# Four-layer mixer network with grouped expert routing and gated embeddings

A Trainium2 kernel in raw Bass, and a series of changes to it. Each change is traced through the code, then its result is given.

Weights stream by DMA through a ring of six `raw` slots; ScalarE copies each arrived slot into one of four `w_hi` buffers and VectorE writes the remainder into `w_lo`, so that TensorE can form a precise product from three matmuls. The semaphores `slot_full`, `hi_ready` and `lo_ready` hand a slot on in that order, and `weights_used`, raised once per slot by its last matmul, releases its buffers to later loads and splits. Each of the four layers runs a mixer, routes tokens to four expert groups while the embedding projection is computed, runs the experts in a runtime loop over the groups, and ends with a gated embedding step. Activations pass through PSUM banks, which ScalarE and VectorE empty under counted semaphores. The views of `work` and `emb` are reused from phase to phase under those same counts.

## The inputs

The reference program's inputs, by name, type and shape:

~~~text
x: float32 [1, 256, 1024]
p: float32 [4, 1, 256, 256]
a_w_in: float32 [2, 1024, 3072]
a_conv_w: float32 [2, 3, 1024]
a_w_out: float32 [2, 1024, 1024]
b_w_in: float32 [1, 1024, 6144]
b_w_out: float32 [1, 2048, 1024]
c_w_in: float32 [1, 1024, 6144]
c_ln_g: float32 [1, 3072]
c_ln_b: float32 [1, 3072]
c_w_s: float32 [1, 4, 128, 128]
c_b_s: float32 [1, 4, 128]
c_w_out: float32 [1, 3072, 1024]
router_w: float32 [1024, 16]
router_b: float32 [16]
moe_w_gate: float32 [4, 16, 1024, 512]
moe_w_up: float32 [4, 16, 1024, 512]
moe_w_down: float32 [4, 16, 512, 1024]
ln_g: float32 [4, 2, 1024]
ln_b: float32 [4, 2, 1024]
ple_w_proj: float32 [4, 256, 1024]
ple_w_gate: float32 [4, 1024, 1024]
ple_b_gate: float32 [4, 1024]
~~~

## The kernel

This version passes the check below. Parts that the changes do not touch are left out, as marked.

~~~python
import numpy as np
import concourse.bass as bass
from concourse import mybir
from contextlib import ExitStack
P = 128
D = 1024
SEQ = 256
T = SEQ // P
DEPTH = 4
KD = D // P
NB = 512
HEADS, DK, DV = 4, 256, 512
VD = HEADS * DV
SGU, SGROUPS = 3 * D, 4
SGD = SGU // SGROUPS
SVB = SGD // 2
NE, NG, EPG = 16, 4, 4
FE = D // 2
PLE = 256
NBLK = NG + 1
ALPHA = float((2 * DEPTH) ** 0.25)
LN_EPS = 1e-5
RING = 6
HIGH = 4
SLOT = 4 * NB
W_SLOTS_EXPERT = 6
W_SLOTS_GROUP = EPG * W_SLOTS_EXPERT
MIXER_SLOTS = {0: (2 * 3 * D // NB, 4), 1: (2 * (2 * D + 2 * VD) // NB, 2 * VD // NB),
# ... lines 29 to 63 left out
def build(nc, A, out):
    F = mybir.dt.float32
    FR = mybir.dt.float32r
    I32 = mybir.dt.int32
    ALU = mybir.AluOpType
    ACT = mybir.ActivationFunctionType
    X = mybir.AxisListType.X
    starts = slot_starts()
    ctx = ExitStack()
    with ctx:
        def sb(name, *shape, dt=F):
            return ctx.enter_context(nc.sbuf_tensor(name, [P, *shape], dt))
        def sem(name):
            return ctx.enter_context(nc.semaphore(name))
        WORK = 18432
        sb("arena", WORK + RING * SLOT + T * D)
        arena_at = nc.sbuf_base - 4 * (WORK + RING * SLOT + T * D)
        def arena(name, offset, *shape, dt=F):
            return nc.alloc_sbuf_tensor_at(name, [P, *shape], dt, offset=arena_at + 4 * offset)
# ... lines 83 to 126 left out
        psum = ctx.enter_context(nc.psum_tensor("psum", [P, 8, NB], F))
        def view(start, size, pattern, of=work, **dims):
            return of[:, start:start + size].rearrange(pattern, **dims)
        def pair(hi, lo, size, pattern, **dims):
            return [view(a, size, pattern, of=work_r, **dims) for a in (hi, lo)]
# ... lines 132 to 141 left out
        sT = view(16384, HEADS * 3 * P, "p (h n) -> p h n", h=HEADS)
        rot = view(17920, T * DK, "p (t a n) -> p t a n", t=T, a=2)
        oT = pair(0, 12288, VD // P * SEQ, "p (j n) -> p j n", j=VD // P)
        su = view(0, T * SGU, "p (t n) -> p t n", t=T)
        sv = view(6144, T * SGU, "p (t n) -> p t n", t=T)
        c_ln = view(12288, 2 * SGU, "p (a n) -> p a n", a=2)
        uvT = [view(12288, T * SGU, "p (j t n) -> p j t n", of=work_r, t=T, n=P),
               view(6144, T * SGU, "p (t j n) -> p j t n", of=work_r, t=T, n=P)]
        pick = view(0, T * NBLK * P, "p (t n) -> p t n", t=T)
        place = view(1280, NBLK * SEQ, "p (b n) -> p b n", of=work_r, b=NBLK)
        xg = pair(2560, 3584, KD * P, "p (j n) -> p j n", j=KD)
        y = pair(4608, 9728, NBLK * D, "p (b n) -> p b n", b=NBLK)
        hid = view(14848, 2 * FE, "p (a n) -> p a n", a=2)
        hT = pair(15872, 16896, 2 * FE, "p (a j n) -> p a j n", a=2, j=4)
        logitsT = view(2560, SEQ, "p n -> p n")
        cmp1, cmp2 = [view(a, T * NG * 16, "p (r i j) -> p r i j", i=4, j=4) for a in (2816, 2944)]
        ple = view(0, T * D, "p (t n) -> p t n", t=T)
        sgu_w = emb[:, 0, 0:512].rearrange("p (g s) -> p g s", g=SGROUPS)
        sgu_wT = emb[:, 0, 512:1024].rearrange("p (g s) -> p g s", g=SGROUPS)
        decay = emb[:, 0, :].rearrange("p (h n) -> p h n", h=HEADS)
        p_in = emb[:, 1, 0:T * PLE].rearrange("p (t n) -> p t n", t=T)
        pT = [emb_r[:, D + 512 * i:D + 512 * (i + 1)].rearrange("p (j n) -> p j n", j=2) for i in (1, 0)]
        s_const = sem("constants_loaded")
        s_x = [sem(f"x_loaded{t}") for t in range(T)]
        s_ident = sem("identity_loaded")
        hi_ready, lo_ready = sem("hi_ready"), sem("lo_ready")
        rw_zeroed, logitsT_in_psum, logitsT_ready = (sem("rw_zeroed"), sem("logitsT_in_psum"),
                                                     sem("logitsT_ready"))
        rw_hi_ready, rw_ready = sem("rw_hi_ready"), sem("rw_ready")
        xt_hi = sem("xt_hi")
        pt_hi, xg_hi, ht_hi, y_hi = sem("pt_hi"), sem("xg_hi"), sem("ht_hi"), sem("y_hi")
        oT_hi = sem("oT_hi")
        s_ones, comb_ready = sem("ones_set"), sem("comb_ready")
        slot_full = [sem(f"slot_full{i}") for i in range(RING)]
        weights_used = sem("weights_used")
        xt_in_psum, xt_ready = sem("xt_in_psum"), sem("xt_ready")
        x_tile_ready = sem("x_tile_ready")
        mix_done, mix_read = sem("mix_done"), sem("mix_read")
        dve_step = sem("dve_step")
        p_loaded, lnp_loaded, bg_loaded = sem("p_loaded"), sem("lnp_loaded"), sem("bg_loaded")
        pt_in_psum, pt_ready = sem("pt_in_psum"), sem("pt_ready")
        logits_done, score_ready = sem("logits_done"), sem("score_ready")
        emb_in_psum, emb_ready = sem("emb_in_psum"), sem("emb_ready")
        ghot_ready, rank_in_psum = sem("ghot_ready"), sem("rank_in_psum")
        flag_ready, pick_ready = sem("flag_ready"), sem("pick_ready")
        xg_in_psum, xg_ready = sem("xg_in_psum"), sem("xg_ready")
        cg_in_psum, cg_ready = sem("cg_in_psum"), sem("cg_ready")
        place_in_psum, y_banks_free = sem("place_in_psum"), sem("y_banks_free")
        sig_ready, silu_ready, h_ready = sem("sig_ready"), sem("silu_ready"), sem("h_ready")
        ht_in_psum, ht_ready = sem("ht_in_psum"), sem("ht_ready")
        ffn_done = sem("ffn_done")
        ple_done, ple_arg, ple_sig = sem("ple_done"), sem("ple_arg"), sem("ple_sig")
# ... lines 194 to 212 left out
        OV = ["full", "split_hi", "split_lo", "ht_hi", "y_hi", "used", "sig", "silu", "h", "ht_in_psum", "ht", "y_saved"]
        ov = [{n: sem(f"over_{n}{i}") for n in OV} for i in range(DEPTH)]
        N_CONST = 9
        block = ctx.enter_context(nc.Block())
        def wait_block(eng, L, b, t, tile0):
            if t == 0:
                eng.wait_ge(tile0, b + 1)
            else:
                eng.wait_ge(weights_used, starts[L][0] + 2 * (b + 1))
        def wait_rows(eng, L, t, tile0, count, end):
            if t == 0:
                eng.wait_ge(tile0, count)
            else:
                eng.wait_ge(weights_used, end)
        def group_jobs(q):
            return [(2 * q + i, t) for t in range(T) for i in range(2)]
        def expert_slots(L, i):
            return starts[L][2] + 2 * (i + 1)
        GATE_AT, UP_AT, LAST_AT = (0, 2, 5, 8), (1, 3, 6, 9), 11
        @block.sync
        def _(sp):
            def load(n, src):
                if n >= RING:
                    sp.wait_ge(weights_used, n - RING + 1)
                sp.dma_start(raw[:, n % RING, :], src).then_inc(slot_full[n % RING], 16)
            def load_columns(n, w, order):
                v = w.rearrange("(p j) n -> p j n", j=KD)
                for b in order:
                    for half in range(2):
                        if n >= RING:
                            sp.wait_ge(weights_used, n - RING + 1)
                        sp.dma_start(raw[:, n % RING, :].rearrange("p (j n) -> p j n", j=4),
                                     v[:, 4 * half:4 * half + 4, b * NB:(b + 1) * NB]
                                     ).then_inc(slot_full[n % RING], 16)
                        n += 1
                        if n == 2:
                            load_x(1)
                return n
            def load_x(t):
                sp.dma_start(x[:, t, :], A["x"][0, t * P:(t + 1) * P, :]).then_inc(s_x[t], 16)
            sp.dma_start(ident[:, :], A["identity"]).then_inc(s_ident, 16)
            load_x(0)
            for L in range(DEPTH):
# ... lines 256 to 277 left out
                with sp.Fori(0, NG) as g:
                    for i, (w, e) in enumerate(order):
                        for half in range(2):
                            k = n_exp + 2 * i + half
                            sp.wait_ge(weights_used, k - RING + 1 + W_SLOTS_GROUP * g)
                            sp.dma_start(raw[:, k % RING, :], w[g, e, :, half * SLOT:(half + 1) * SLOT]
                                         ).then_inc(slot_full[k % RING], 16)
                v = A["ple_w_gate"][L].rearrange("(p j) n -> p (j n)", j=KD)
                for i in range(4):
# ... lines 287 to 289 left out
                with sp.If(crowded > 0):
                    group = sp.value_load(flag[0:1, 0:1], min_val=1, max_val=NG)
                    sp.wait_ge(weights_used, n_gate)
                    sp.wait_ge(lo_ready, n_gate + 4)
                    for e in range(EPG):
                        if e:
# ... lines 296 to 305 left out
            for t in range(T):
                sp.wait_ge(x_tile_ready, 2 * (3 * DEPTH - 1) + t + 1)
                sp.dma_start(out[0, t * P:(t + 1) * P, :], x[:, t, :]).then_inc(s_out, 16)
            sp.wait_ge(s_out, 16 * T)
# ... lines 310 to 324 left out
            def load_norm(L, i):
                pool.dma_start(ln_par[:, 0, :], A["ln_g"][L, i].partition_broadcast(P)).then_inc(lnp_loaded, 16)
                pool.dma_start(ln_par[:, 1, :], A["ln_b"][L, i].partition_broadcast(P)).then_inc(lnp_loaded, 16)
# ... lines 328 to 348 left out
        def _(pe):
            mm = nc.tensor.matmul
            def quarters(n):
                return (w_hi[:, n % HIGH, :].rearrange("p (j n) -> p j n", j=4),
                        w_lo[:, n % RING, :].rearrange("p (j n) -> p j n", j=4))
            def slot(n):
                pe.wait_ge(lo_ready, n + 1)
                return quarters(n)
            def product(out, lhs, rhs, start, stop):
                mm(out, lhs[0], rhs[0], start=start, stop=False)
                mm(out, lhs[0], rhs[1], start=False, stop=False)
                return mm(out, lhs[1], rhs[0], start=False, stop=stop)
            def part(v, *at):
                return [a[at] for a in v]
            ALL = slice(None)
            def transpose4(bank, chunks):
                for i, c in enumerate(chunks):
                    last = nc.tensor.transpose(psum[:, bank, i * P:(i + 1) * P], c, ident[:, :])
                return last
            def transpose_tile(k, t):
                if k == 0:
                    pe.wait_ge(s_x[t], 16)
                else:
                    pe.wait_ge(x_tile_ready, 2 * (k - 1) + t + 1)
                v = x[:, t, :].rearrange("p (c j) -> p j c", j=KD)
                for q in range(2):
                    transpose4(4 + 2 * t + q, [v[:, 4 * q + i, :] for i in range(4)]).then_inc(xt_in_psum, 1)
            def turned_tile(k, t):
                pe.wait_ge(xt_ready, 4 * k + 2 * (t + 1))
            def turn_p(L):
                pe.wait_ge(p_loaded, 16 * (L + 1))
                for t in range(T):
                    v = p_in[:, t, :].rearrange("p (c j) -> p j c", j=2)
                    for j in range(2):
                        last = nc.tensor.transpose(psum[:, 2, j * SEQ + t * P:j * SEQ + (t + 1) * P],
                                                   v[:, j, :], ident[:, :])
                last.then_inc(pt_in_psum, 1)
            def project_slot(L, q, t, i):
# ... lines 387 to 396 left out
                if t == 1:
                    last.then_inc(weights_used, 1)
                elif half == 1:
                    last.then_inc(proj_in_psum[L], 1)
            def project_group(L, q):
                for t in range(T):
                    for i in range(4):
                        project_slot(L, q, t, i)
            def first_group(L):
# ... lines 406 to 414 left out
                turned_tile(3 * L, 1)
                pe.wait_ge(pt_ready, L + 1)
                if L % 3 == 2:
                    pe.wait_ge(sw_ready, 1)
                for i in range(4):
                    project_slot(L, 0, 1, i)
            def rows_slot(n, count, lhs, q, t, i, done):
# ... lines 422 to 427 left out
                if t == 1:
                    last.then_inc(weights_used, 1)
                elif s == count - 1:
                    last.then_inc(done, 1)
            xv = [a[:, :, :] for a in xT]
            def tiled(v):
                return [a.rearrange("p j (t n) -> p j t n", t=T) for a in v]
            def rows_group(n, count, lhs, q, t, done):
                for i in range(min(4, count)):
                    rows_slot(n, count, lhs, q, t, i, done)
            def last_group(L, n, count, lhs, q, first=0):
                for i in range(first, 4):
                    if i == 3:
                        transpose_tile(3 * L + 1, 0)
                    rows_slot(n, count, lhs, q, 1, i, mix_done)
# ... lines 443 to 472 left out
                def turn_qk(src):
                    for k in range(4 * src, 4 * src + 4):
                        t, q = k // 2 % 2, k % 2
                        pe.wait_ge(qk_ready, t + 1)
                        if k >= 4:
                            pe.wait_ge(mt_ready[L], k - 3)
                        c0 = src * D + q * NB
                        transpose4(4 + k % 4, [qk[:, t, c0 + i * P:c0 + (i + 1) * P] for i in range(4)]
                                   ).then_inc(mt_in_psum[L], 1)
# ... lines 482 to 501 left out
                def turn(k):
                    h, c = divmod(k, 2)
                    pe.wait_ge(o_ready, k + 1)
                    v = rg[:, c, h * DV:(h + 1) * DV].rearrange("p (c j) -> p j c", j=4)
                    transpose4(4 + k % 4, [v[:, i, :] for i in range(4)]).then_inc(oT_in_psum, 1)
# ... lines 507 to 549 left out
                def turn(m):
                    pe.wait_ge(uv_ready, (8, 12, 16)[m])
                    for k in range(4 * m, 4 * m + 4):
                        s, t = divmod(k, 2)
                        v = su[:, t, s * NB:(s + 1) * NB].rearrange("p (c j) -> p j c", j=4)
                        transpose4(4 + k % 4, [v[:, i, :] for i in range(4)]).then_inc(mt_in_psum[L], 1)
# ... lines 556 to 564 left out
                pe.wait_ge(proj_ready[L], 24)
                turn(0)
                for q in range(2):
                    pe.wait_ge(mt_ready[L], 4 * (q + 1))
                    rows_group(n, 12, uvT, q, 0, mix_done)
                    spatial(q + 2)
                    for i in range(4):
                        if i == 3:
                            turn(q + 1)
                        rows_slot(n, 12, uvT, q, 1, i, mix_done)
                pe.wait_ge(mt_ready[L], 12)
                rows_group(n, 12, uvT, 2, 0, mix_done)
                last_group(L, n, 12, uvT, 2)
            def route(L):
                def logits(t):
                    for i in range(2):
                        for j in range(KD):
                            last = mm(psum[:, 4, t * P:(t + 1) * P], rw_pad[:, j, :],
                                      xT[i][:, j, t * P:(t + 1) * P],
                                      start=i == 0 and j == 0, stop=i == 1 and j == KD - 1)
                    return last
                pe.wait_ge(rw_ready, 1)
                turned_tile(3 * L + 1, 0)
                logits(0)
                rows_group(starts[L][1], 1, tiled(pT), 0, 0, emb_in_psum)
                pe.wait_ge(mix_read, L + 1)
                rows_group(starts[L][1], 1, tiled(pT), 0, 1, emb_in_psum)
                transpose_tile(3 * L + 1, 1)
                turned_tile(3 * L + 1, 1)
                logits(1).then_inc(logitsT_in_psum, 1)
                pe.wait_ge(logitsT_ready, L + 1)
                for t in range(T):
                    last = mm(psum[:, 6, t * NE:(t + 1) * NE], logitsT[:, t * P:(t + 1) * P], fold[:, :],
                              start=True, stop=True)
                last.then_inc(logits_done, 1)
                mm(psum[:, 5, 0:8], ones[:, :], small[:, 24:32], start=True, stop=False)
                pe.wait_ge(ghot_ready, L + 1)
                mm(psum[:, 5, 4:8], ones[:, :], ghot[:, 0, :], start=False, stop=False)
                mm(psum[:, 5, 0:8], before[:, :], ghot[:, :, :], start=False, stop=True
                   ).then_inc(rank_in_psum, 1)
                mm(psum[:, 7, 0:4], ones[:, :], ghot[:, 0, :], start=True, stop=False)
                mm(psum[:, 7, 0:4], ones[:, :], ghot[:, 1, :], start=False, stop=True
                   ).then_inc(rank_in_psum, 1)
            def gather(block):
                for q in range(2):
                    for i in range(4):
                        for t in range(T):
                            v = x[:, t, :].rearrange("p (c j) -> p j c", j=KD)
                            last = mm(psum[:, q, i * P:(i + 1) * P], v[:, 4 * q + i, :],
                                      pick[:, t, bass.ts(block, P)], start=t == 0, stop=t == T - 1)
                    last.then_inc(xg_in_psum, 1)
            def wide(bank, w, half):
                for i in range(4):
                    last = product(psum[:, bank, :], part(xg, ALL, 4 * half + i), part(w, ALL, i),
                                   half == 0 and i == 0, half == 1 and i == 3)
                return last
            def turn_hidden(e):
                v = hid[:, e % 2, :].rearrange("p (c j) -> p j c", j=4)
                return transpose4(4, [v[:, i, :] for i in range(4)])
            def down(e, w, half):
                for i in range(2):
                    for c in range(2):
                        last = product(psum[:, 6 + c, :], part(hT, ALL, e % 2, 2 * half + i),
                                       part(w, ALL, 2 * i + c), e == 0 and half == 0 and i == 0,
                                       e == EPG - 1 and half == 1 and i == 1)
                return last
            def put_back(b, t, c, start, stop):
                for i in range(2):
                    last = mm(psum[:, 2 * t + c, :], place[:, b, t * P:(t + 1) * P],
                              y[i][:, b, c * NB:(c + 1) * NB], start=start and i == 0, stop=stop and i == 1)
                return last
            def experts(L):
# ... lines 637 to 657 left out
                with pe.Fori(0, NG) as g:
                    def take(i, half):
                        k = n0 + 2 * i + half
                        pe.wait_ge(lo_ready, k + 1 + W_SLOTS_GROUP * g)
                        return quarters(k)
                    def pass_wide(i, bank):
                        wide(bank, take(i, 0), 0).then_inc(weights_used, 1)
                        wide(bank, take(i, 1), 1).then_inc(weights_used, 1)
                    def pass_turn(e):
                        pe.wait_ge(h_ready, EPG * (NG * L) + e + 1 + EPG * g)
                        turn_hidden(e).then_inc(ht_in_psum, 1)
                    def pass_down(i, e, half):
                        if half == 0:
                            pe.wait_ge(ht_ready, EPG * NG * L + e + 1 + EPG * g)
                        if e == 0 and half == 0:
                            pe.wait_ge(y_banks_free, 11 * L + 3 + 2 * g)
                        down(e, take(i, half), half).then_inc(weights_used, 1)
                    pe.wait_ge(xg_ready, 10 * L + 2 + 2 * g)
                    pass_wide(0, 0)
# ... lines 677 to 697 left out
                def put_back_all(blocks):
                    for t in range(T):
                        for b in range(blocks):
                            if b == NG - 1:
                                pe.wait_ge(y_banks_free, 11 * (L + 1))
                            for c in range(2):
                                last = put_back(b, t, c, b == 0, b == blocks - 1)
                        last.then_inc(ffn_done, 1)
# ... lines 706 to 708 left out
                        def take(i):
                            k = W_SLOTS_EXPERT * e + i
                            pe.wait_ge(o["split_lo"], k + 1)
                            return (w_hi[:, k % HIGH, :].rearrange("p (j n) -> p j n", j=4),
                                    w_lo[:, k % RING, :].rearrange("p (j n) -> p j n", j=4))
# ... lines 714 to 736 left out
                experts(L)
                transpose_tile(3 * L + 2, 0)
                turned_tile(3 * L + 2, 0)
                for i in range(4):
                    if i == 3:
                        transpose_tile(3 * L + 2, 1)
                    rows_slot(starts[L][3], 4, tiled(xv), 0, 0, i, ple_done)
                turned_tile(3 * L + 2, 1)
                for i in range(4):
                    if i == 3 and L + 1 < DEPTH:
                        transpose_tile(3 * L + 3, 0)
                    rows_slot(starts[L][3], 4, tiled(xv), 0, 1, i, ple_done)
        @block.scalar
        def _(act):
            split = [0]
            def copy(dst, src, func=ACT.Copy):
                return nc.scalar.activation(dst, src, func)
            def quad(bank):
                return psum[:, bank, :].rearrange("p (j n) -> p j n", j=4)
            def split_slot(n, later=0, arrivals=0):
                act.wait_ge(slot_full[n % RING], 16 * (n // RING + 1) + arrivals)
                if n >= HIGH:
                    act.wait_ge(weights_used, n - HIGH + 1 + later)
                copy(w_hi[:, n % HIGH, :], raw[:, n % RING, :]).then_inc(hi_ready, 1)
            def split_behind(used):
                while split[0] < min(used + HIGH, starts[-1][3] + 4):
                    split_slot(split[0])
                    split[0] += 1
            def save_tile(k, t):
                for q in range(2):
                    act.wait_ge(xt_in_psum, 4 * k + 2 * t + q + 1)
                    copy(xT[0][:, 4 * q:4 * q + 4, t * P:(t + 1) * P], quad(4 + 2 * t + q)).then_inc(xt_hi, 1)
            def save_group(L, q, save):
                n = starts[L][0] + 4 * q
                split_behind(n)
                for b, t in group_jobs(q):
                    wait_block(act, L, b, t, proj_in_psum[L])
                    save(b, t, psum[:, 2 * t + b % 2, :]).then_inc(proj_ready[L], 1)
                    if t:
                        split_behind(n + 2 * (b % 2 + 1))
            def first_group(L, save):
                n = starts[L][0]
                split_behind(n)
                save_tile(3 * L, 1)
                act.wait_ge(pt_in_psum, L + 1)
                copy(pT[0], psum[:, 2, :].rearrange("p (j n) -> p j n", j=2)).then_inc(pt_hi, 1)
                if L % 3 == 2:
                    act.wait_ge(sw_in_psum, 1)
                    copy(sgu_wT, quad(3)).then_inc(sw_ready, 1)
                save_group(L, 0, save)
            def conv_mixer(L):
                n = starts[L][0]
                def save(b, t, bank):
                    b = (b + 2) % 6
                    return copy(bch[:, t, b * NB:(b + 1) * NB], bank)
                first_group(L, save)
                save_group(L, 1, save)
                split_behind(n + 8)
                for k in range(4):
                    act.wait_ge(mt_in_psum[L], k + 1)
                    t, q = divmod(k, 2)
                    copy(zT[:, 4 * q:4 * q + 4, 2 + t * P:2 + (t + 1) * P], quad(4 + k)).then_inc(mt_ready[L], 1)
                act.wait_ge(mt_ready[L], 4)
                act.wait_ge(pad_ready[L], 1)
                if L == 0:
                    act.wait_ge(s_const, 16 * N_CONST)
                for j in range(KD):
# ... lines 804 to 815 left out
                for k in range(4):
                    t, q = divmod(k, 2)
                    act.wait_ge(conv_ready[L], k + 1)
                    at = (slice(None), slice(4 * q, 4 * q + 4), bass.ts(t, P))
                    copy(gT[0][at], bT[at]).then_inc(conv_hi[L], 1)
            def retention_mixer(L):
                def save(b, t, bank):
                    if b < 4:
                        dst = qk[:, t, b * NB:(b + 1) * NB]
                    elif b < 8:
                        dst = rv[:, t, (b - 4) * NB:(b - 3) * NB]
                    else:
                        dst = rg[:, t, (b - 8) * NB:(b - 7) * NB]
                    return copy(dst, bank, ACT.Copy if b < 8 else ACT.Sigmoid)
                def save_qkT(src):
                    for k in range(4 * src, 4 * src + 4):
                        t, q = k // 2 % 2, k % 2
                        act.wait_ge(mt_in_psum[L], k + 1)
                        copy(qkT[:, src, 4 * q:4 * q + 4, t * P:(t + 1) * P], quad(4 + k % 4)
                             ).then_inc(mt_ready[L], 1)
                def save_oT(first):
                    for k in range(first, first + 4):
                        h, c = divmod(k, 2)
                        act.wait_ge(oT_in_psum, k + 1)
                        copy(oT[0][:, 4 * h:4 * h + 4, c * P:(c + 1) * P], quad(4 + k % 4)).then_inc(oT_hi, 1)
# ... lines 841 to 866 left out
                def save(b, t, bank):
                    dst = sv if b < 6 else su
                    return copy(dst[:, t, b % 6 * NB:(b % 6 + 1) * NB], bank, ACT.Gelu)
                def save_uvT(m):
                    for k in range(4 * m, 4 * m + 4):
                        s, t = divmod(k, 2)
                        act.wait_ge(mt_in_psum[L], k + 1)
                        copy(uvT[0][:, 4 * s:4 * s + 4, t, :], quad(4 + k % 4)).then_inc(uv_hi, 1)
# ... lines 875 to 890 left out
            def save_gather(first):
                for q in range(2):
                    act.wait_ge(xg_in_psum, first + q)
                    copy(xg[0][:, 4 * q:4 * q + 4, :], quad(q)).then_inc(xg_hi, 1)
            def save_embedding(L, t):
                wait_rows(act, L, t, emb_in_psum, L + 1, starts[L][2])
                for c in range(2):
                    copy(emb[:, t, c * NB:(c + 1) * NB], psum[:, 2 * t + c, :]).then_inc(emb_ready, 1)
            def route(L):
                act.wait_ge(logitsT_in_psum, L + 1)
# ... lines 901 to 909 left out
            def experts(L):
                n0, s0 = EPG * NG * L, starts[L][2]
                with act.Fori(0, NG) as g:
                    def sigmoid(e):
                        act.wait_ge(weights_used, expert_slots(L, GATE_AT[e]) + W_SLOTS_GROUP * g)
                        copy(hid[:, e % 2, :], psum[:, e % 2 * 2, :], ACT.Sigmoid).then_inc(sig_ready, 1)
                    def save_hT(e):
                        act.wait_ge(ht_in_psum, n0 + e + 1 + EPG * g)
                        copy(hT[0][:, e % 2, :, :], quad(4)).then_inc(ht_hi, 1)
                    for m in range(W_SLOTS_GROUP):
                        if m in (1, 5, 11, 17):
# ... lines 921 to 923 left out
                        if m == 23:
                            act.wait_ge(weights_used, expert_slots(L, LAST_AT) + W_SLOTS_GROUP * g)
                            for c in range(2):
                                copy(y[0][:, g, c * NB:(c + 1) * NB], psum[:, 6 + c, :]).then_inc(y_hi, 1)
                        split_slot(s0 + m + HIGH, W_SLOTS_GROUP * g, 16 * (W_SLOTS_GROUP // RING) * g)
                        if m == 19:
# ... lines 930 to 933 left out
                with act.If(crowded > 0):
                    o = ov[L]
                    for e in range(EPG):
                        act.wait_ge(o["full"], 16 * W_SLOTS_EXPERT * (e + 1))
                        if e == 0:
                            act.wait_ge(lo_ready, starts[L][3] + 4)
                        for k in range(W_SLOTS_EXPERT * e, W_SLOTS_EXPERT * (e + 1)):
                            if k >= HIGH:
                                act.wait_ge(o["used"], k - HIGH + 1)
                            copy(w_hi[:, k % HIGH, :], raw[:, k % RING, :]).then_inc(o["split_hi"], 1)
                        act.wait_ge(o["used"], W_SLOTS_EXPERT * e + 2)
                        copy(hid[:, e % 2, :], psum[:, 0, :], ACT.Sigmoid).then_inc(o["sig"], 1)
                        act.wait_ge(o["ht_in_psum"], e + 1)
                        copy(hT[0][:, e % 2, :, :], quad(4)).then_inc(o["ht_hi"], 1)
                    act.wait_ge(o["used"], W_SLOTS_GROUP)
                    for c in range(2):
                        copy(y[0][:, NG, c * NB:(c + 1) * NB], psum[:, 6 + c, :]).then_inc(o["y_hi"], 1)
                    act.wait_ge(o["full"], 16 * (W_SLOTS_GROUP + 4))
                    for k in range(starts[L][3], starts[L][3] + 4):
                        copy(w_hi[:, k % HIGH, :], raw[:, k % RING, :]).then_inc(o["split_hi"], 1)
            save_tile(0, 0)
            for L in range(DEPTH):
# ... lines 956 to 975 left out
                    copy(ple[:, t, :], ple[:, t, :], ACT.Sigmoid).then_inc(ple_sig, 1)
        @block.vector
        def _(dve):
            steps = [0]
            def step(ins):
                steps[0] += 1
                ins.then_inc(dve_step, 1)
            def link(ins, beside=None):
                step(ins)
                done = steps[0]
                if beside is not None:
                    beside()
                dve.wait_ge(dve_step, done)
            tt, ts, stt = nc.vector.tensor_tensor, nc.vector.tensor_scalar, nc.vector.scalar_tensor_tensor
            split = [0]
            def rest(lo, whole, hi):
                return tt(lo, whole, hi.bitcast(F), ALU.subtract)
            def quad(bank):
                return psum[:, bank, :].rearrange("p (j n) -> p j n", j=4)
            def split_slot(n, later=0):
                dve.wait_ge(hi_ready, n + 1 + later)
                rest(w_lo[:, n % RING, :], raw[:, n % RING, :], w_hi[:, n % HIGH, :]).then_inc(lo_ready, 1)
            def split_behind(used):
                while split[0] < min(used + HIGH, starts[-1][3] + 4):
                    split_slot(split[0])
                    split[0] += 1
            def save_tile(k, t):
                for q in range(2):
                    dve.wait_ge(xt_hi, 4 * k + 2 * t + q + 1)
                    at = (slice(None), slice(4 * q, 4 * q + 4), bass.ts(t, P))
                    rest(xT[1][at], quad(4 + 2 * t + q), xT[0][at]).then_inc(xt_ready, 1)
            def residual(t, bank0):
                for c in range(2):
                    xs = x[:, t, c * NB:(c + 1) * NB]
                    step(stt(xs, xs, ALPHA, psum[:, bank0 + 2 * t + c, :], ALU.mult, ALU.add))
            def moments(parts, beside=None):
                m = len(parts)
                mv, var, sq, rstd = nmv[:, 0:m, :], nvar[:, 0:m], nsq[:, 0:m], nrstd[:, 0:m]
                jobs = iter(() if beside is None else [lambda i=i: beside(i) for i in range(2)])
                for i, v in enumerate(parts):
                    step(nc.vector.bn_aggr(nmv[:, i, :], v))
                dve.wait_ge(dve_step, steps[0])
                link(ts(var, mv[:, :, 1], LN_EPS, -0.5, ALU.add, ALU.mult), next(jobs, None))
                link(ts(rstd.bitcast(I32), var.bitcast(I32), -0.5,
                        float(0x5F3759DF - (1 << 22) - (1 << 30)), ALU.mult, ALU.add), next(jobs, None))
                for _ in range(3):
                    if m == 1:
                        link(stt(sq, rstd, var, rstd, ALU.mult, ALU.mult))
                    else:
                        link(tt(sq, rstd, rstd, ALU.mult))
                        link(tt(sq, sq, var, ALU.mult))
                    link(stt(rstd, sq, 1.5, rstd, ALU.add, ALU.mult))
                return [(nmv[:, i, 0:1], nrstd[:, i:i + 1]) for i in range(m)]
            def first_group(L):
                n = starts[L][0]
                split_behind(n)
                save_tile(3 * L, 1)
                dve.wait_ge(pt_hi, L + 1)
                rest(pT[1], psum[:, 2, :].rearrange("p (j n) -> p j n", j=2), pT[0]).then_inc(pt_ready, 1)
                split_behind(n + 4)
            def layer_norm(t, k, banks_read=None):
                ready = steps[0]
                for c in range(2):
                    dve.wait_ge(dve_step, ready - 1 + c)
                    step(nc.vector.bn_stats(stats[:, t, c, :], x[:, t, c * NB:(c + 1) * NB]))
                dve.wait_ge(dve_step, steps[0])
                if banks_read is not None:
                    dve.sem_inc(banks_read, 1)
                dve.wait_ge(lnp_loaded, 32 * (k + 1))
                def subtract_mean(i):
                    cols = slice(i * NB, (i + 1) * NB)
                    step(stt(x[:, t, cols], x[:, t, cols], nmv[:, 0, 0:1], ln_par[:, 0, cols],
                             ALU.subtract, ALU.mult))
                [(_, rstd)] = moments([stats[:, t, 0:2, :]], subtract_mean)
                dve.wait_ge(dve_step, steps[0])
                stt(x[:, t, :], x[:, t, :], rstd, ln_par[:, 1, :], ALU.mult, ALU.add
                    ).then_inc(x_tile_ready, 1)
            def conv_mixer(L):
                n = starts[L][0]
                nc.vector.memset(zT[:, :, 0:2], 0.0).then_inc(pad_ready[L], 1)
                first_group(L)
                split_behind(n + 5)
# ... lines 1058 to 1080 left out
                for k in range(4):
                    t, q = divmod(k, 2)
                    at = (slice(None), slice(4 * q, 4 * q + 4), bass.ts(t, P))
                    dve.wait_ge(mt_in_psum[L], 4 + k + 1)
                    tt(bT[at], quad(4 + k), conv[at], ALU.mult).then_inc(conv_ready[L], 1)
                    if k % 2:
                        for q in range(2):
                            dve.wait_ge(conv_hi[L], 2 * t + q + 1)
                            at = (slice(None), slice(4 * q, 4 * q + 4), bass.ts(t, P))
                            rest(gT[1][at], bT[at], gT[0][at]).then_inc(gT_ready[L], 1)
                split_behind(n + 12)
                if L == 0:
                    dve.wait_ge(rw_hi_ready, 1)
                    rest(rw_pad[:, :, NE:2 * NE], rw[:, :, :], rw_pad[:, :, 0:NE]).then_inc(rw_ready, 1)
            def rotary(L, t, step):
                v = qk[:, t, :].rearrange("p (h a n) -> p h a n", h=2 * HEADS, a=2)
# ... lines 1097 to 1105 left out
            def retention_mixer(L):
# ... lines 1107 to 1116 left out
                def silu_of(q, t):
                    for i in range(2):
                        k = 4 * (q - 4) + 2 * t + i
                        dve.wait_ge(proj_ready[L], 17 + k)
                        b = 2 * (q - 4) + i
                        gs = rg[:, t, b * NB:(b + 1) * NB]
                        tt(gs, gs, psum[:, 2 * t + i, :], ALU.mult).then_inc(g_ready, 1)
                def save_rest(k):
                    h, c = divmod(k, 2)
                    dve.wait_ge(oT_hi, k + 1)
                    at = (slice(None), slice(4 * h, 4 * h + 4), bass.ts(c, P))
                    rest(oT[1][at], quad(4 + k % 4), oT[0][at]).then_inc(oT_ready, 1)
                def normalize(first):
                    jobs = range(first, first + 4)
# ... lines 1131 to 1167 left out
            def sgu_mixer(L):
# ... lines 1169 to 1191 left out
                def gate(m):
                    for k in range(4 * m, 4 * m + 4):
                        b, c = divmod(k, 2)
                        us = su[:, c, b * SVB:(b + 1) * SVB]
                        dve.wait_ge(vs_in_psum, k + 1)
                        stt(us, psum[:, 4 + k % 4, 0:SVB], sgu_b[:, b // 2:b // 2 + 1], us, ALU.add, ALU.mult
                            ).then_inc(uv_ready, 1)
                def save_uvT(m):
                    for k in range(4 * m, 4 * m + 4):
                        s, t = divmod(k, 2)
                        dve.wait_ge(uv_hi, k + 1)
                        at = (slice(None), slice(4 * s, 4 * s + 4), t)
                        rest(uvT[1][at], quad(4 + k % 4), uvT[0][at]).then_inc(mt_ready[L], 1)
                dve.wait_ge(v_ready, 12)
                dve.wait_ge(proj_ready[L], 20)
# ... lines 1207 to 1217 left out
            def route(L):
                TG = T * NG
# ... lines 1220 to 1269 left out
                link(nc.vector.tensor_reduce(bigmax[:, :], big[:, :], X, ALU.max))
                nc.vector.tensor_copy(flag[:, :], bigmax[:, :]).then_inc(flag_ready, 1)
                split_behind(starts[L][1] - 1)
            def save_gather(first):
                for q in range(2):
                    dve.wait_ge(xg_hi, first + q)
                    at = (slice(None), slice(4 * q, 4 * q + 4))
                    rest(xg[1][at], quad(q), xg[0][at]).then_inc(xg_ready, 1)
            def experts(L):
                n0, s0 = EPG * NG * L, starts[L][2]
# ... lines 1280 to 1288 left out
                with dve.Fori(0, NG) as g:
                    def hidden(e):
                        k = n0 + e + 1 + EPG * g
                        s = hid[:, e % 2, :]
                        dve.wait_ge(sig_ready, k)
                        tt(s, s, psum[:, e % 2 * 2, :], ALU.mult).then_inc(silu_ready, 1)
                        dve.wait_ge(silu_ready, k)
                        dve.wait_ge(weights_used, expert_slots(L, UP_AT[e]) + W_SLOTS_GROUP * g)
                        stt(s, psum[:, e % 2 * 2 + 1, :], cg[:, bass.ds(4 * g + e, 1)], s,
                            ALU.mult, ALU.mult).then_inc(h_ready, 1)
                    def save_hT(e):
                        dve.wait_ge(ht_hi, n0 + e + 1 + EPG * g)
                        rest(hT[1][:, e % 2, :, :], quad(4), hT[0][:, e % 2, :, :]).then_inc(ht_ready, 1)
                    for m in range(W_SLOTS_GROUP):
                        if m in (3, 7, 13, 19):
# ... lines 1304 to 1306 left out
                        if m == 23:
                            for c in range(2):
                                cols = slice(c * NB, (c + 1) * NB)
                                dve.wait_ge(y_hi, 2 * NG * L + c + 1 + 2 * g)
                                rest(y[1][:, g, cols], psum[:, 6 + c, :], y[0][:, g, cols]
                                     ).then_inc(y_banks_free, 1)
# ... lines 1313 to 1318 left out
                with dve.If(crowded > 0):
                    o = ov[L]
                    for e in range(EPG):
# ... lines 1322 to 1330 left out
                        stt(s, psum[:, 1, :], cg[:, 4 * NG + e:4 * NG + e + 1], s,
                            ALU.mult, ALU.mult).then_inc(o["h"], 1)
                        dve.wait_ge(o["ht_hi"], e + 1)
                        rest(hT[1][:, e % 2, :, :], quad(4), hT[0][:, e % 2, :, :]).then_inc(o["ht"], 1)
                    for c in range(2):
                        cols = slice(c * NB, (c + 1) * NB)
# ... lines 1337 to 1385 left out
def kernel(**inputs):
# ... lines 1387 to 1392 left out
    for name, a in arrays.items():
        feed[f"in_{name}"] = a
        aps[name] = nc.dram_tensor(f"in_{name}", a.shape, mybir.dt.from_np(a.dtype), kind="ExternalInput").ap()
    out = nc.dram_tensor("out", (1, SEQ, D), mybir.dt.float32, kind="ExternalOutput").ap()
# ... lines 1397 to 1400 left out
~~~

## The check

Each version is built for the chip and then run in the instruction-level simulator with its race detector on. The run must end, and the outputs must be finite and agree with the reference within bounds. A version can fail by a data race (a PSUM bank conflict among them), a semaphore race, a deadlock, NaN or inf, wrong values, a read of memory that it has not written, or a refusal by the build. The simulator fills memory that was never written with NaN and refuses most reads of bytes that still belong to an earlier tile.

## Change 1, to the kernel above

~~~diff
--- before.py
+++ after.py
@@ -160,7 +160,9 @@
         sgu_wT = emb[:, 0, 512:1024].rearrange("p (g s) -> p g s", g=SGROUPS)
         decay = emb[:, 0, :].rearrange("p (h n) -> p h n", h=HEADS)
         p_in = emb[:, 1, 0:T * PLE].rearrange("p (t n) -> p t n", t=T)
-        pT = [emb_r[:, D + 512 * i:D + 512 * (i + 1)].rearrange("p (j n) -> p j n", j=2) for i in (1, 0)]
+        pT = emb[:, 1, 512:1024].rearrange("p (j n) -> p j n", j=2)
+        proj_slots = [at[1] for at in starts]
+        passed = sb("passed", 2, DEPTH)
         s_const = sem("constants_loaded")
         s_x = [sem(f"x_loaded{t}") for t in range(T)]
         s_ident = sem("identity_loaded")
@@ -169,7 +171,7 @@
                                                      sem("logitsT_ready"))
         rw_hi_ready, rw_ready = sem("rw_hi_ready"), sem("rw_ready")
         xt_hi = sem("xt_hi")
-        pt_hi, xg_hi, ht_hi, y_hi = sem("pt_hi"), sem("xg_hi"), sem("ht_hi"), sem("y_hi")
+        xg_hi, ht_hi, y_hi = sem("xg_hi"), sem("ht_hi"), sem("y_hi")
         oT_hi = sem("oT_hi")
         s_ones, comb_ready = sem("ones_set"), sem("comb_ready")
         slot_full = [sem(f"slot_full{i}") for i in range(RING)]
@@ -583,12 +585,24 @@
                                       xT[i][:, j, t * P:(t + 1) * P],
                                       start=i == 0 and j == 0, stop=i == 1 and j == KD - 1)
                     return last
+                n_proj = starts[L][1]
+                w_proj = raw[:, n_proj % RING, :].rearrange("p (j c n) -> p j c n", j=2, c=2)
+                def embed(t):
+                    pe.wait_ge(lo_ready, n_proj + 1)
+                    for j in range(2):
+                        for c in range(2):
+                            for h in range(2):
+                                rows = slice(h * 64, (h + 1) * 64)
+                                tokens = slice(t * P + h * 64, t * P + (h + 1) * 64)
+                                last = mm(psum[rows, 2 * t + c, :], pT[:, j, tokens], w_proj[:, j, c, :],
+                                          start=j == 0, stop=j == 1)
+                    return last
                 pe.wait_ge(rw_ready, 1)
                 turned_tile(3 * L + 1, 0)
                 logits(0)
-                rows_group(starts[L][1], 1, tiled(pT), 0, 0, emb_in_psum)
+                embed(0).then_inc(emb_in_psum, 1)
                 pe.wait_ge(mix_read, L + 1)
-                rows_group(starts[L][1], 1, tiled(pT), 0, 1, emb_in_psum)
+                embed(1).then_inc(weights_used, 1)
                 transpose_tile(3 * L + 1, 1)
                 turned_tile(3 * L + 1, 1)
                 logits(1).then_inc(logitsT_in_psum, 1)
@@ -755,6 +769,10 @@
                 return psum[:, bank, :].rearrange("p (j n) -> p j n", j=4)
             def split_slot(n, later=0, arrivals=0):
                 act.wait_ge(slot_full[n % RING], 16 * (n // RING + 1) + arrivals)
+                if n in proj_slots:
+                    at = proj_slots.index(n)
+                    copy(passed[:, 0, at:at + 1], ident[:, 0:1]).then_inc(hi_ready, 1)
+                    return
                 if n >= HIGH:
                     act.wait_ge(weights_used, n - HIGH + 1 + later)
                 copy(w_hi[:, n % HIGH, :], raw[:, n % RING, :]).then_inc(hi_ready, 1)
@@ -779,7 +797,7 @@
                 split_behind(n)
                 save_tile(3 * L, 1)
                 act.wait_ge(pt_in_psum, L + 1)
-                copy(pT[0], psum[:, 2, :].rearrange("p (j n) -> p j n", j=2)).then_inc(pt_hi, 1)
+                copy(pT, psum[:, 2, :].rearrange("p (j n) -> p j n", j=2)).then_inc(pt_ready, 1)
                 if L % 3 == 2:
                     act.wait_ge(sw_in_psum, 1)
                     copy(sgu_wT, quad(3)).then_inc(sw_ready, 1)
@@ -994,6 +1012,10 @@
                 return psum[:, bank, :].rearrange("p (j n) -> p j n", j=4)
             def split_slot(n, later=0):
                 dve.wait_ge(hi_ready, n + 1 + later)
+                if n in proj_slots:
+                    at = proj_slots.index(n)
+                    nc.vector.tensor_copy(passed[:, 1, at:at + 1], ident[:, 0:1]).then_inc(lo_ready, 1)
+                    return
                 rest(w_lo[:, n % RING, :], raw[:, n % RING, :], w_hi[:, n % HIGH, :]).then_inc(lo_ready, 1)
             def split_behind(used):
                 while split[0] < min(used + HIGH, starts[-1][3] + 4):
@@ -1030,8 +1052,6 @@
                 n = starts[L][0]
                 split_behind(n)
                 save_tile(3 * L, 1)
-                dve.wait_ge(pt_hi, L + 1)
-                rest(pT[1], psum[:, 2, :].rearrange("p (j n) -> p j n", j=2), pT[0]).then_inc(pt_ready, 1)
                 split_behind(n + 4)
             def layer_norm(t, k, banks_read=None):
                 ready = steps[0]
~~~

The embedding projection now multiplies an unsplit `pT` by the raw weight slot in 64-row pieces, and `split_slot` writes one `passed` column for that slot instead of splitting it. Two things are to be checked: whether `raw[:, n_proj % RING, :]` has arrived and stays unchanged until `embed(1)` finishes, and whether `pT` is completely written before `embed` and not overwritten by `save_embedding` before its last read.

`MIXER_SLOTS` gives layer 0 12 + 4 mixer slots, so `n_proj` is 16 and its ring slot is 16 % 6 = 4. ScalarE waits for `slot_full[4]` at 16 * (2 + 1) = 48 before its copy into `passed` raises `hi_ready` to 17. VectorE waits for 17 before its own copy raises `lo_ready` to 17, which `embed` awaits, so the slot has arrived. The early return means no `rest` runs for it. The next load into ring slot 4 is slot 22, held until `weights_used` reaches 22 - 6 + 1 = 17. That increment sits on the last matmul of `embed(1)`, and the Trainium skill's TensorE page states that matmuls complete in program order, so `raw` stays intact.

One activation writes all 512 words of `pT` and raises `pt_ready`, which TensorE awaits in `first_group`, ahead of `route`. `pT` is `emb[:, 1, 512:1024]`; `save_embedding(L, 0)` writes only `emb[:, 0]`. For t = 1, `wait_rows` requires `weights_used` at `starts[L][2]`, 17 in layer 0, the same increment. Both places hold.

Verdict: it passes the check.

Result: the version passed the check.

## Change 2, on top of change 1

~~~diff
--- before.py
+++ after.py
@@ -161,8 +161,7 @@
         decay = emb[:, 0, :].rearrange("p (h n) -> p h n", h=HEADS)
         p_in = emb[:, 1, 0:T * PLE].rearrange("p (t n) -> p t n", t=T)
         pT = emb[:, 1, 512:1024].rearrange("p (j n) -> p j n", j=2)
-        proj_slots = [at[1] for at in starts]
-        passed = sb("passed", 2, DEPTH)
+        proj_slots = {at[1] for at in starts}
         s_const = sem("constants_loaded")
         s_x = [sem(f"x_loaded{t}") for t in range(T)]
         s_ident = sem("identity_loaded")
@@ -770,8 +769,7 @@
             def split_slot(n, later=0, arrivals=0):
                 act.wait_ge(slot_full[n % RING], 16 * (n // RING + 1) + arrivals)
                 if n in proj_slots:
-                    at = proj_slots.index(n)
-                    copy(passed[:, 0, at:at + 1], ident[:, 0:1]).then_inc(hi_ready, 1)
+                    act.sem_inc(hi_ready, 1)
                     return
                 if n >= HIGH:
                     act.wait_ge(weights_used, n - HIGH + 1 + later)
@@ -1013,8 +1011,7 @@
             def split_slot(n, later=0):
                 dve.wait_ge(hi_ready, n + 1 + later)
                 if n in proj_slots:
-                    at = proj_slots.index(n)
-                    nc.vector.tensor_copy(passed[:, 1, at:at + 1], ident[:, 0:1]).then_inc(lo_ready, 1)
+                    dve.sem_inc(lo_ready, 1)
                     return
                 rest(w_lo[:, n % RING, :], raw[:, n % RING, :], w_hi[:, n % HIGH, :]).then_inc(lo_ready, 1)
             def split_behind(used):
~~~

For the projection slots, both `split_slot` functions now raise their semaphore with `sem_inc` instead of a one-column copy into `passed`, which is removed. Two things are to be checked: whether each `hi_ready` count still implies that all earlier scalar copies into `w_hi` have completed, and whether each `lo_ready` count still implies that all earlier `rest` writes to `w_lo` have completed.

Layer 0 has 12 + 4 mixer slots in `MIXER_SLOTS`, so its projection slot is 16. For slot 15 ScalarE issues the copy into `w_hi[:, 3, :]`, whose attached increment takes `hi_ready` to 16 on completion. For slot 16 `split_slot` waits only for `slot_full[4]` at 48, which a DMA raises, and then runs `act.sem_inc(hi_ready, 1)`. That increment belongs to the sequencer. The Trainium skill's PSUM page states that the sequencer waits for earlier instructions to be dispatched, not completed, so such an increment is no completion signal.

A possible order of events is then: copy 15 is dispatched and still writing, slot 16 has already arrived, and the `sem_inc` moves `hi_ready` from 15 to 16. VectorE's `dve.wait_ge(hi_ready, n + 1 + later)` with n = 15 passes, and `rest` subtracts a `w_hi[:, 3, :]` that is not complete.

The `lo_ready` increment for slot 16 stands later on VectorE, behind its wait for `hi_ready` at 17. The slot 15 wait is met before it, and it can be satisfied by two different increments.

Verdict: it fails with a semaphore race.

Result: the version failed with a semaphore race.

~~~text
SemaphoreRace: DVE (I-10851) waits for semaphore $104 hi_ready >= 16, which can be met by Activation (I-8940) (incremented it to 16) and also by Activation (I-8942) (incremented it to 17): on hardware the wait may pass after either.
~~~

## Change 3, on top of change 1

~~~diff
--- before.py
+++ after.py
@@ -769,10 +769,6 @@
                 return psum[:, bank, :].rearrange("p (j n) -> p j n", j=4)
             def split_slot(n, later=0, arrivals=0):
                 act.wait_ge(slot_full[n % RING], 16 * (n // RING + 1) + arrivals)
-                if n in proj_slots:
-                    at = proj_slots.index(n)
-                    copy(passed[:, 0, at:at + 1], ident[:, 0:1]).then_inc(hi_ready, 1)
-                    return
                 if n >= HIGH:
                     act.wait_ge(weights_used, n - HIGH + 1 + later)
                 copy(w_hi[:, n % HIGH, :], raw[:, n % RING, :]).then_inc(hi_ready, 1)
@@ -1012,10 +1008,6 @@
                 return psum[:, bank, :].rearrange("p (j n) -> p j n", j=4)
             def split_slot(n, later=0):
                 dve.wait_ge(hi_ready, n + 1 + later)
-                if n in proj_slots:
-                    at = proj_slots.index(n)
-                    nc.vector.tensor_copy(passed[:, 1, at:at + 1], ident[:, 0:1]).then_inc(lo_ready, 1)
-                    return
                 rest(w_lo[:, n % RING, :], raw[:, n % RING, :], w_hi[:, n % HIGH, :]).then_inc(lo_ready, 1)
             def split_behind(used):
                 while split[0] < min(used + HIGH, starts[-1][3] + 4):
~~~

Both `split_slot` functions lose their projection-slot branch, so that slot is split into `w_hi` and `w_lo` again while `embed` still reads `raw`. Two things are to be checked: whether the writes to `w_hi` and `w_lo` for that slot come after the last reads of their previous contents, and whether `lo_ready` at `n_proj + 1` still implies that the raw slot has arrived.

In layer 0 the projection slot is 12 + 4 = 16. ScalarE's copy into `w_hi[:, 0, :]` waits for `weights_used` at 16 - 4 + 1 = 13, after the matmuls of slot 12. The write to `w_lo[:, 4, :]` follows `hi_ready` 17, `slot_full[4]` 48 and a load that waited for `weights_used` 11, so slot 10 is finished with. The same chain puts the arrival before `lo_ready` 17. Both places hold.

What remains is what `raw[:, 4, :]` contains after `rest`. The arena counts `RING * SLOT` once and takes 4 * (18432 + 12288 + 2048) bytes, 128 KiB. With `w_hi` at 32 KiB, a second 48 KiB ring would reach 208 KiB, all that the Trainium skill's SBUF page gives as usable, with `ln_par` (8 KiB) still to place. `work` holds the phase views while slots are being split, so `w_lo`, indexed by the same `n % RING`, lies on `raw`, and `rest` works in place.

`embed(0)` waits for `lo_ready` 17, raised by that very `rest`, and then reads `raw[:, 4, :]`. Those bytes now belong to `w_lo` and hold only the remainder, so the read is of overwritten memory.

Verdict: it reads memory that it has not written, or goes out of bounds.

Result: the version read memory that it had not written, or went out of bounds.

~~~text
RuntimeError: Attempt to read data for sbuf tensor raw_51 (id: 9) accessed memory that's potentially conflicting with
  - w_lo_52 (line 82, 
~~~

## Change 4, on top of change 1

~~~diff
--- before.py
+++ after.py
@@ -769,10 +769,6 @@
                 return psum[:, bank, :].rearrange("p (j n) -> p j n", j=4)
             def split_slot(n, later=0, arrivals=0):
                 act.wait_ge(slot_full[n % RING], 16 * (n // RING + 1) + arrivals)
-                if n in proj_slots:
-                    at = proj_slots.index(n)
-                    copy(passed[:, 0, at:at + 1], ident[:, 0:1]).then_inc(hi_ready, 1)
-                    return
                 if n >= HIGH:
                     act.wait_ge(weights_used, n - HIGH + 1 + later)
                 copy(w_hi[:, n % HIGH, :], raw[:, n % RING, :]).then_inc(hi_ready, 1)
~~~

The scalar engine's `split_slot` copies the projection slot into `w_hi` again, while the vector engine keeps its one-column copy into `passed`. Two things are to be checked: whether the copy into `w_hi[:, n % HIGH, :]` waits for the last readers of that buffer's previous contents, and whether `hi_ready` and `lo_ready` still count every slot once and in order.

In layer 0 the projection slot is 12 + 4 = 16, and 16 % 4 = 0. The copy into `w_hi[:, 0, :]` now meets `act.wait_ge(weights_used, n - HIGH + 1 + later)`, a wait for 13. The thirteenth increment rides on the last t = 1 matmul of slot 12, the previous owner. The other reader, VectorE's `rest` for slot 12, had to raise `lo_ready` to 13 before those matmuls could start. The buffer is therefore free. `embed` reads `raw`, so nothing reads this copy, and slot 20 replaces it only after `weights_used` 17, from `embed(1)`.

The copy carries `.then_inc(hi_ready, 1)`, giving 17 for slot 16 on completion. VectorE waits for 17, and its copy into `passed[:, 1, at:at + 1]` raises `lo_ready` to 17 once. Each layer has its own column of `passed`, so those writes never meet. Because VectorE still returns before `rest`, the raw slot is not replaced by a remainder, and `embed`'s wait for 17 still implies `slot_full[4]` at 48. Both counts advance once per slot.

Verdict: it passes the check.

Result: the version passed the check.
